# A change to a kernel

A Trainium2 kernel in raw Bass. Each change is traced through the code before it is run; then its result is given, and at the end why.

## The inputs

From the reference program:

~~~python
D_MODEL = 1024
BATCH = 1
SEQ = 512
DEPTH = 1
DEC_BATCH = 8
DEC_SEQ = 1
PAST_LEN = 4096
PAGE_SIZE = 128
D_A = D_MODEL
D_B = D_MODEL
GROUP = 128
CONV_A_W = 31
CONV_B_W = 3
CONV_F_W = 3
D_FF = 2816
D_IN = 2 * D_A + 3 * D_B + 2 * D_MODEL
RMS_EPS = 1e-6
LN_EPS = 1e-5
kernel_name = "hybrid_conformer_shortconv_convffn_step"
_drawn_inputs = setup_inputs
def setup_inputs(seed: int = 0) -> dict:
    key = jax.random.key(seed)
    ks = jax.random.split(key, 24)
    f32 = jnp.float32
    nrm = lambda k, shape, s: (jax.random.normal(k, shape, f32) * s)
    return {
        "x_prompt": nrm(ks[0], (BATCH, SEQ, D_MODEL), 1.0),
        "x_sample": nrm(ks[1], (DEC_BATCH, DEC_SEQ, D_MODEL), 1.0),
        "state_conv_a": nrm(ks[2], (DEPTH, DEC_BATCH, CONV_A_W - 1, D_A), 0.5),
        "state_conv_b": nrm(ks[3], (DEPTH, DEC_BATCH, CONV_B_W - 1, D_B), 0.5),
        "state_conv_ffn": nrm(ks[4], (DEPTH, DEC_BATCH, CONV_F_W - 1, D_FF), 1.0),
        "g_mix": 1.0 + nrm(ks[5], (DEPTH, D_MODEL), 0.02),
        "w_in": nrm(ks[6], (DEPTH, D_MODEL, D_IN), D_MODEL ** -0.5),
        "conv_a_w": nrm(ks[7], (DEPTH, CONV_A_W, D_A), CONV_A_W ** -0.5),
        "conv_a_b": nrm(ks[8], (DEPTH, D_A), 0.02),
        "ln_a_g": 1.0 + nrm(ks[9], (DEPTH, D_A), 0.02),
        "ln_a_b": nrm(ks[10], (DEPTH, D_A), 0.02),
        "w_a_out": nrm(ks[11], (DEPTH, D_A, D_MODEL), D_A ** -0.5),
        "conv_b_w": nrm(ks[12], (DEPTH, CONV_B_W, D_B), CONV_B_W ** -0.5),
        "w_b_out": nrm(ks[13], (DEPTH, D_B, D_MODEL), D_B ** -0.5),
        "w_o": nrm(ks[14], (DEPTH, D_MODEL, D_MODEL), D_MODEL ** -0.5),
        "g_ffn": 1.0 + nrm(ks[15], (DEPTH, D_MODEL), 0.02),
        "w_up": nrm(ks[16], (DEPTH, D_MODEL, 2 * D_FF), D_MODEL ** -0.5),
        "conv_f_w": nrm(ks[17], (DEPTH, CONV_F_W, D_FF), CONV_F_W ** -0.5),
        "w_down": nrm(ks[18], (DEPTH, D_FF, D_MODEL), D_FF ** -0.5),
        "g_final": 1.0 + nrm(ks[19], (D_MODEL,), 0.02),
    }
def setup_inputs(seed=0):
    import zlib
    import numpy as np
    out = dict(_drawn_inputs(seed))
    spreads = {}
    factors = {'conv_a_b': 4.754, 'ln_a_g': 7.707, 'ln_a_b': 8.0, 'g_ffn': 2.911, 'g_final': 2.836}
    for name, (base, spread) in spreads.items():
        noise = np.random.default_rng([zlib.crc32(name.encode()), seed]).standard_normal(out[name].shape)
        drawn = base * np.exp(spread * noise) if base else spread * noise
        out[name] = __import__('jax').numpy.asarray(drawn.astype(out[name].dtype))
    for name, factor in factors.items():
        out[name] = (out[name] * factor).astype(out[name].dtype)
    return out
~~~

## The kernel

This version passes the check below. Parts that the changes do not touch are left out, as marked.

~~~python
from contextlib import ExitStack
import concourse.bass as bass
from concourse import mybir
P = 128
ALU = mybir.AluOpType
ACT = mybir.ActivationFunctionType
F32 = mybir.dt.float32
F32R = mybir.dt.float32r
X = mybir.AxisListType.X
RMS_EPS = 1e-6
LN_EPS = 1e-5
RING = 4
POOL_TAPS = 10
DVE_TAPS = (15, 2, 4)
START = 1
def build(nc, x_prompt, x_sample, state_a, state_b, state_f, g_mix, w_in, conv_a_w, conv_a_b, ln_a_g, ln_a_b,
          w_a_out, conv_b_w, w_b_out, w_o, g_ffn, w_up, conv_f_w, w_down, g_final,
          y_prompt, y_sample, a_prompt, b_prompt, f_prompt, a_sample, b_sample, f_sample):
    _, SEQ, D = x_prompt.shape
    B = x_sample.shape[0]
    WA, WB = conv_a_w.shape[1], conv_b_w.shape[1]
    FF = w_down.shape[1]
    KT = D // P
    FT = FF // P
    N = SEQ + B
    H = N // 2
    PADA, PADB = WA - 1, WB - 1
    TT = SEQ // P
    POOL_N, DVE_N = POOL_TAPS, sum(DVE_TAPS)
    TAP_CUTS = [sum(DVE_TAPS[:j]) for j in range(len(DVE_TAPS) + 1)]
    MIX_N = DVE_TAPS[0]
    assert POOL_N + DVE_N == WA
    assert KT == 8 and FT == 22 and WB == 3 and N % 4 == 0 and H <= 512
    C_WA, C_BA, C_LG, C_LB, C_GM, C_GF, C_WB = 0, WA, WA + 1, WA + 2, WA + 3, WA + 4, WA + 5
    C_SB = C_WB + WB
    NC = C_SB + B * PADB
    CF_W = B * PADB
    NCF = CF_W + WB
    G_MIX, G_B, G_BOUT, G_GATE, G_AOUT, G_O, G_UP = 0, 32, 40, 48, 64, 72, 80
    G_DOWN = G_UP + 2 * FT
    KSPLIT = (6, 6, 5, 5)
    KFIRST = (0, 6, 12, 17)
    S_Q, S_V, S_M, S_H, S_G = 0, 8, 16, 24, 32
    SQUARE_STEPS = {2 + j: (2 * j, 2 * j + 1) for j in range(KT // 2)}
    ROOT_STEP = KT - 1
    with ExitStack() as ctx:
        def sb(name, shape, dt=F32, stack=ctx):
            return stack.enter_context(nc.sbuf_tensor(name, shape, dt))
        def sem(name):
            return ctx.enter_context(nc.semaphore(name))
        ident = sb("ident", [P, P])
# ... lines 52 to 54 left out
        stat = sb("stat", [P, 24])
        raw = sb("raw", [P, RING, KT, P])
        w_hi = sb("w_hi", [P, RING, KT, P], F32R)
        w_lo = sb("w_lo", [P, RING, KT, P], F32R)
        xT = sb("xT", [P, KT, N])
# ... lines 60 to 64 left out
        UW = PADA + N
# ... lines 66 to 68 left out
        FREE = KT * (3 * N + UW) - 2 * (FT - KT) * N
# ... lines 70 to 74 left out
        y = sb("y", [P, TT + 1, D], F32, final)
        gf_row = sb("gf_row", [P, D], F32, final)
        sq_junk = sb("sq_junk", [P, D], F32, final)
        final.close()
        prods = sb("prods", [P, POOL_N - 1, SEQ])
        sb("mid_before_rows", [P, (TT + 3) * D - (POOL_N - 1) * SEQ])
        a_pack = sb("a_pack", [P, (PADA + B) * KT])
        tail_b = sb("tail_b", [P, PADB + B, KT])
        stage = sb("stage", [P, 4, P])
        assert (TT + 3) * D + (PADA + PADB + 2 * B) * KT + 4 * P <= 2 * KT * N and (TT + 3) * D >= (2 * KT - 3) * N
        psum = ctx.enter_context(nc.psum_tensor("psum", [P, 8, 512], F32))
        uf = u[:, :, :].rearrange("p t n -> p (t n)")
        tf = tmp[:, :, :].rearrange("p t n -> p (t n)")
        vf = v[:, :, :].rearrange("p t n -> p (t n)")
        gaf = gate_a[:, :, :].rearrange("p t n -> p (t n)")
        ybf = y_b[:, :, :].rearrange("p t n -> p (t n)")
        x_tok = [vf[:, t * D:(t + 1) * D] for t in range(TT)] + [ybf[0:B, D:2 * D]]
        TOK = [(TT, B)] + [(t, P) for t in range(TT)]
        Y_TOK = [(t, P) for t in range(TT - 1)] + [(TT, B)]
        crow = ybf[0:NC, 0:D]
        rms_inv = gate_a[:, 0, :]
        unit_row = gaf[:, N:N + P]
        diag = [gaf[:, N + (t + 1) * P:N + (t + 2) * P] for t in range(TT + 1)]
        u0 = KT * UW - FREE
        frow = uf[0:NCF, 0:FF]
        rinv = uf[:, u0:u0 + N]
        up_n = uf[:, u0 + N:u0 + 2 * N]
        cst_f = uf[:, u0 + 2 * N:u0 + 2 * N + FT * NCF].rearrange("p (t c) -> p t c", c=NCF)
        s2_at = u0 + 2 * N + FT * NCF
        ssum = uf[:, s2_at:s2_at + N]
        ones = uf[:, s2_at + N:s2_at + N + P]
        y_sq = ssum[:, 0:(TT + 1) * KT].rearrange("p (t n) -> p t n", n=KT)
        assert s2_at + N + P <= KT * UW and FF <= u0 + 2 * N
        tail_f = cst[:, :, :].rearrange("p t c -> p (t c)")[:, 0:(PADB + B) * FT].rearrange("p (r t) -> p r t", t=FT)
        t0, t1, t2 = (tmp[:, k, :] for k in range(3))
        h_tmp = [t0, t1, t2, cx[:, PADB:PADB + N]]
        win = t0[:, 0:B * WA].rearrange("p (b k) -> p b k", k=WA)
        win_w = t1[:, 0:B * WA].rearrange("p (b k) -> p b k", k=WA)
        SH = B * PADA // 2
# ... lines 114 to 118 left out
        ms, rs = stat[:, 0:5], stat[:, 5:10]
# ... lines 120 to 123 left out
        const_set, stat_set, ident_set = sem("const_set"), sem("stat_set"), sem("ident_set")
# ... lines 125 to 129 left out
        xT_half = sem("xT_half")
        hi_done, lo_done, mm_done, evicted = sem("hi_done"), sem("lo_done"), sem("mm_done"), sem("evicted")
        act_hi, act_lo, prod_done = sem("act_hi"), sem("act_lo"), sem("prod_done")
        u_done, prod_in, pool_sum, conv_b, tail_b_done = (sem(n) for n in ("u_done", "prod_in", "pool_sum", "conv_b", "tail_b_done"))
        tap_merged = sem("tap_merged")
        dve_tap = [sem(f"dve_tap{group}") for group in range(len(DVE_TAPS))]
        a_packed, a_turned, a_staged, state_turned, win_done, win_conv, v_done = (
            sem(n) for n in ("a_packed", "a_turned", "a_staged", "state_turned", "win_done", "win_conv", "v_done"))
        sum_zero, vsum_done, mean_done, frow_turned, cst_f_done = (
            sem(n) for n in ("sum_zero", "vsum_done", "mean_done", "frow_turned", "cst_f_done"))
        centred, squared, ssum_done, var_done, var_eps, var_root, rinv_done = (
            sem(n) for n in ("centred", "squared", "ssum_done", "var_done", "var_eps", "var_root", "rinv_done"))
        yb_gated, v_norm, v_sig, v_affine, table_set = (sem(n) for n in ("yb_gated", "v_norm", "v_sig", "v_affine", "table_set"))
        conv_f, fg_tail, silu_done = sem("conv_f"), sem("fg_tail"), sem("silu_done")
        f_turned, f_staged = sem("f_turned"), sem("f_staged")
        y_turned, y_scaled, y_squared, y_sq_set, y_sum, y_stat, y_root, y_inv, y_done = (
            sem(n) for n in ("y_turned", "y_scaled", "y_squared", "y_sq_set", "y_sum", "y_stat", "y_root", "y_inv", "y_done"))
        y_done_sc = sem("y_done_sc")
        old_out, state_out = sem("old_out"), sem("state_out")
        y_out = sem("y_out")
        def out_of(t):
            return t + 3
        def merged(i):
            return i + 3
        def summed(i, k):
            return (POOL_N - 1) * i + k + POOL_N
        def halves(ap):
            return ap.rearrange("p (a b) -> p a b", a=2)
        def tile(t, i, lo=0, hi=None):
            hi = t.shape[2] if hi is None else hi
            return t[:, bass.ds(i, 1), lo:hi].rearrange("p o n -> p (o n)")
        def scal(t, i, c):
            return t[:, bass.ds(i, 1), c:c + 1].rearrange("p o c -> p (o c)")
        def acc(s):
            return psum[:, 2 * (s % 2):2 * (s % 2) + 2, 0:H]
        stat_banks = psum[:, 6:8, 0:H]
        def kview(w, rows=None):
            w = w[0] if rows is None else w[0, rows[0]:rows[1], :]
            return w.rearrange("(k p) n -> p k n", p=P)
        wi = kview(w_in)
        COL = {"a_val": 0, "a_gate": D, "b_B": 2 * D, "b_C": 3 * D, "b_x": 4 * D, "g_A": 5 * D, "g_B": 6 * D}
        block = ctx.enter_context(nc.Block())
        @block.sync
        def _(sp):
            sp.dma_start(x_tok[TT], x_sample.rearrange("b s d -> (b s) d")).then_inc(x_in[TT], 16)
            for t in range(TT):
                if t == TT - 1:
                    for r, n, src in ((C_WA, WA, conv_a_w[0]), (C_BA, 1, conv_a_b), (C_LG, 1, ln_a_g), (C_LB, 1, ln_a_b),
                                      (C_GM, 1, g_mix), (C_GF, 1, g_ffn), (C_WB, WB, conv_b_w[0]),
                                      (C_SB, B * PADB, state_b[0].rearrange("b k c -> (b k) c"))):
                        sp.dma_start(crow[r:r + n, :], src).then_inc(rows_in, 16)
                sp.dma_start(x_tok[t], x_prompt[0, t * P:(t + 1) * P, :]).then_inc(x_in[t], 16)
            def load(g, s, src, k=KT):
                sp.wait_ge(lo_done, g - (RING - 1))
                sp.dma_start(raw[:, s, 0:k, :], src).then_inc(raw_in[s], 16)
            def pairs(first, names, w, it):
                for s in range(4):
                    c = names[s % 2] + (s // 2) * P + 2 * P * it
                    load(first + s, s, w[:, :, bass.ds(c, P)])
            for s in range(RING):
                c = (COL["a_val"], COL["a_gate"])[s % 2] + (s // 2) * P
                sp.dma_start(raw[:, s, :, :], wi[:, :, c:c + P]).then_inc(raw_in[s], 16)
            pairs(G_MIX + 4, (COL["b_C"], COL["b_x"]), wi, 0)
            with sp.Fori(1, KT // 2) as it:
                pairs(G_MIX + 8 * it, (COL["a_val"], COL["a_gate"]), wi, it)
                pairs(G_MIX + 8 * it + 4, (COL["b_C"], COL["b_x"]), wi, it)
            def plain(first, w, col):
                with sp.Fori(0, KT // RING) as it:
                    for s in range(RING):
                        load(first + RING * it + s, s, w[:, :, bass.ds(col + s * P + RING * P * it, P)])
            for old, new in ((state_a, a_sample), (state_b, b_sample), (state_f, f_sample)):
                k = old.shape[2]
                sp.dma_start(new[0, :, 0:k - 1, :], old[0, :, 1:k, :]).then_inc(old_out, 16)
            plain(G_B, wi, COL["b_B"])
            plain(G_BOUT, kview(w_b_out), 0)
            with sp.Fori(0, KT // 2) as it:
                pairs(G_GATE + 4 * it, (COL["g_A"], COL["g_B"]), wi, it)
            plain(G_AOUT, kview(w_a_out), 0)
            plain(G_O, kview(w_o), 0)
            wu = kview(w_up)
            with sp.Fori(0, FT // 2) as it:
                pairs(G_UP + 4 * it, (0, FF), wu, it)
            wd = kview(w_down)
            with sp.Fori(0, KT) as n:
                for s in range(RING):
                    load(G_DOWN + RING * n + s, s,
                         wd[:, KFIRST[s]:KFIRST[s] + KSPLIT[s], bass.ds(P * n, P)], KSPLIT[s])
            for j, (t, n) in enumerate(Y_TOK):
                sp.wait_ge(y_done, j + 1)
                out = y_prompt[0, t * P:(t + 1) * P, :] if t < TT else y_sample.rearrange("b s d -> (b s) d")
                sp.dma_start(out, y[0:n, t, :]).then_inc(y_out, 16)
            sp.wait_ge(y_out, 16 * (TT + 1))
            sp.wait_ge(old_out, 16 * 3)
            sp.wait_ge(state_out, 16 * 8)
        @block.gpsimd
        def _(pool):
            pool.sem_inc(pool_sum, summed(0, 0))
            pool.memset(ident[:, :], 0.0).then_inc(ident_set, 1)
            pool.wait_ge(ident_set, 1)
            pool.affine_select(out=ident[:, :], in_=ident[:, :], compare_op=ALU.not_equal, fill=1.0, base=0,
                               pattern=[[-1, P]], channel_multiplier=1).then_inc(ident_set, 1)
            pool.memset(u[:, :, 0:PADA], 0.0).then_inc(const_set, 1)
            pool.memset(cx[:, 0:PADB], 0.0).then_inc(const_set, 1)
            pool.wait_ge(const_set, 2)
            for k in range(1, KT, 2):
                pool.wait_ge(h_hi, k + 1)
                pool.tensor_tensor(act[:, 2 * k + 1, :], h_tmp[k % 4], act[:, 2 * k, :], ALU.subtract).then_inc(h_lo_odd, 1)
            for i in range(KT):
                part = gate_a[:, i, 0:SEQ]
                for k in range(1, POOL_N):
                    pool.wait_ge(prod_in, POOL_N * i + k + 1)
                    pool.wait_ge(pool_sum, summed(i, k - 1))
                    pool.tensor_tensor(part, part, prods[:, k - 1, :], ALU.add).then_inc(pool_sum, 1)
        @block.scalar
        def _(sc):
            for started in (tail_b_done, win_done, fg_tail, silu_done, y_squared):
                sc.sem_inc(started, START)
            def hi_split(g, s, k=KT, first=False):
                if first:
                    sc.wait_ge(raw_in[s], 16)
                else:
                    sc.wait_ge(raw_in[s], (g - s) * (16 // RING) + 16)
                    sc.wait_ge(mm_done, g - (RING - 1))
                sc.activation(w_hi[:, s, 0:k, :], raw[:, s, 0:k, :], ACT.Copy).then_inc(hi_done, 1)
            def evict(g, s, out, func):
                sc.wait_ge(mm_done, g + 1)
                sc.wait_ge(evicted, out_of(g - 1))
                sc.activation(halves(out), acc(s), func).then_inc(evicted, 1)
            def act_hi_split(out, src, sem_, value, scale=None):
                sc.wait_ge(sem_, value)
                if scale is None:
                    sc.activation(out, src, ACT.Copy).then_inc(act_hi, 1)
                else:
                    sc.activation(out, src, ACT.Copy, scale=scale).then_inc(act_hi, 1)
            sc.wait_ge(stat_set, 1)
            sc.activation(rs, ms, ACT.Sqrt).then_inc(table_set, 1)
            for j, (t, n) in enumerate(TOK):
                sc.wait_ge(x_in[t], 16)
                if j > 0:
                    sc.wait_ge(x_squared, j)
                sc.activation(tf[0:n, 0:D], x_tok[t], ACT.Square, accum_out=stat[0:n, 18 + t:19 + t]).then_inc(x_squared, 1)
                sc.wait_ge(x_mean, j + 1)
                sc.activation(rs[0:n, t:t + 1], ms[0:n, t:t + 1], ACT.Sqrt).then_inc(x_root, 1)
            sc.wait_ge(cst_turned, 1)
            sc.activation(cst[:, :, :], psum[:, 6, 0:KT * NC].rearrange("p (t c) -> p t c", c=NC), ACT.Copy).then_inc(cst_done, 1)
            sc.activation(rms_inv[:, SEQ:N], psum[:, 6, KT * NC:KT * NC + B], ACT.Copy).then_inc(rms_copied, 1)
            sc.wait_ge(x_turned, TT + 1)
            sc.activation(xT[:, 0:KT // 2, SEQ - P:SEQ], psum[:, 2 * (TT % 3), :].rearrange("p (k n) -> p k n", k=4),
                          ACT.Copy).then_inc(xT_half, 1)
            sc.wait_ge(rms_spread, TT + 1)
            sc.activation(rms_inv[:, 0:SEQ], psum[:, 7, 0:SEQ], ACT.Copy).then_inc(rms_copied, 1)
            hi_split(0, 0, first=True)
            for k in range(KT):
# ... lines 283 to 289 left out
            def products(i, first, last):
                for k in range(first, last):
                    if k == 0:
                        sc.wait_ge(u_done, START + i + 1)
                        out = tile(gate_a, i, 0, SEQ)
                    else:
                        sc.wait_ge(pool_sum, summed(i - 1, k))
                        out = prods[:, k - 1, :]
                    sc.activation(out, tile(u, i, k, k + SEQ), ACT.Copy, scale=scal(cst, i, C_WA + k)).then_inc(prod_in, 1)
# ... lines 299 to 317 left out
            def load_state(i):
                src = state_a[0].rearrange("b k c -> (b k) c")[:, i * P:(i + 1) * P]
                sc.dma_start(st_row[i % 2], src.rearrange("(h p) c -> p h c", h=2)).then_inc(state_in[i % 2], 16)
# ... lines 321 to 325 left out
            def state_tile(i):
                sc.wait_ge(state_turned, i + 1)
                if i + 2 < KT:
                    load_state(i + 2)
                if i > 0:
                    sc.wait_ge(win_conv, START + 3 * i)
                sc.activation(win[:, :, 0:PADA], psum[:, 4, 0:B * PADA].rearrange("p (b k) -> p b k", k=PADA),
                              ACT.Copy).then_inc(win_done, 1)
                sc.activation(win[:, :, PADA:WA].rearrange("p b k -> p (b k)"), tile(u, i, PADA + SEQ, UW),
                              ACT.Copy).then_inc(win_done, 1)
            def b_step(i, s):
                state_tile(i)
                sc.wait_ge(pool_sum, summed(KT - 1, POOL_N - 1))
                act_hi_split(tile(mid, 2 * i), t2, evicted, out_of(G_B + i))
                hi_split(G_B + RING + i, s)
# ... lines 341 to 366 left out
            def gate_step(it, s):
                g = G_GATE + RING * it + s
                i = 2 * it + s // 2
                if s % 2 == 0:
                    evict(g, s, tile(gate_a, i), ACT.Sigmoid)
                else:
                    sc.wait_ge(yb_gated, START + i)
                    evict(g, s, t1, ACT.Sigmoid)
                hi_split(g + RING, s)
            def square(t):
                sc.wait_ge(centred, t + 1)
                if t > 0:
                    sc.wait_ge(ssum_done, START + t)
                sc.activation(t0, v[:, t, :], ACT.Square).then_inc(squared, 1)
            def swish(t):
                sc.wait_ge(v_norm, t + 1)
                sc.wait_ge(prod_done, START + t)
                sc.activation(t0, v[:, t, :], ACT.Sigmoid, scale=cst[:, t, C_LG:C_LG + 1],
                              bias=cst[:, t, C_LB:C_LB + 1]).then_inc(v_sig, 1)
                sc.activation(v[:, t, :], v[:, t, :], ACT.Identity, scale=cst[:, t, C_LG:C_LG + 1],
                              bias=cst[:, t, C_LB:C_LB + 1]).then_inc(v_affine, 1)
# ... lines 388 to 416 left out
            with sc.Fori(0, KT // RING) as it:
                for s in range(RING):
                    i = RING * it + s
                    sc.wait_ge(ssum_done, START + KT + i)
                    act_hi_split(tile(mid, 2 * i), tile(xT, i), evicted, out_of(G_O + i), scal(cst, i, C_GF))
                    sc.activation(t0, tile(xT, i), ACT.Square).then_inc(squared, 1)
                    hi_split(G_O + RING + i, s)
            sc.wait_ge(var_eps, 2)
            sc.activation(rinv, rinv, ACT.Sqrt).then_inc(var_root, 1)
            sc.activation(rs, ms, ACT.Silu).then_inc(table_set, 1)
            with sc.Fori(0, FT // 2) as it:
                for s in range(RING):
# ... lines 429 to 431 left out
                    if s % 2 == 0:
                        sc.wait_ge(evicted, out_of(g))
                        sc.activation(tail_f[:, :, bass.ds(i, 1)].rearrange("p r o -> p (r o)"),
                                      cx[:, SEQ:SEQ + PADB + B], ACT.Copy).then_inc(fg_tail, 1)
                        sc.wait_ge(conv_f, START + 6 * i + 6)
                        sc.wait_ge(prod_done, START + 2 * KT + i)
                        sc.activation(t1, t0, ACT.Silu).then_inc(silu_done, 1)
                    else:
                        act_hi_split(tile(act, 2 * i), t2, prod_done, START + 2 * KT + i + 1)
            sc.wait_ge(mm_done, G_DOWN)
            sc.dma_start(gf_row[:, :], g_final.rearrange("(o d) -> o d", o=1).broadcast_to([P, D])).then_inc(gf_in, 16)
            nf, hb = PADB * FT, B // 2
            sc.wait_ge(act_lo, START + S_G + FT)
            for j in range(3):
                sc.wait_ge(f_turned, j + 1)
                n = nf if j == 0 else hb * FT
                sc.activation(f_stage[j][0:n, :], psum[0:n, 4 + j, 0:P], ACT.Copy).then_inc(f_staged, 1)
                sc.wait_ge(f_staged, j + 1)
                if j == 0:
                    sc.dma_start(f_prompt[0, 0].rearrange("r (t c) -> (r t) c", c=P), f_stage[j][0:n, :]).then_inc(state_out, 16)
                else:
                    sc.dma_start(f_sample[0, (j - 1) * hb:j * hb, PADB - 1, :].rearrange("b (t c) -> b t c", c=P),
                                 f_stage[j][0:n, :]).then_inc(state_out, 16)
            sc.activation(rs, ms, ACT.Sqrt).then_inc(table_set, 1)
            def y_square(n, par):
                for t in range(TT + 1):
                    rows = P if t < TT else B
                    src = psum[:, 4 + 2 * par, t * P:(t + 1) * P] if t < TT else psum[0:B, 5 + 2 * par, 0:P]
                    sc.activation(sq_junk[0:rows, t * P:(t + 1) * P], src, ACT.Square,
                                  accum_out=y_sq[0:rows, t, bass.ds(n, 1)]).then_inc(y_squared, 1)
            def down_split(n, s):
                hi_split(G_DOWN + RING * n + RING + s, s, KSPLIT[s])
            sc.wait_ge(y_sq_set, 1)
            for s in range(RING):
                down_split(0, s)
            with sc.Fori(0, KT // 2 - 1) as it:
                for par in range(2):
                    n = 2 * it + par
                    down_split(n + 1, 0)
                    sc.wait_ge(y_scaled, START + 2 * n + 2)
                    sc.wait_ge(y_squared, START + (TT + 1) * n)
                    down_split(n + 1, 1)
                    y_square(n, par)
                    down_split(n + 1, 2)
                    down_split(n + 1, 3)
            for n in (KT - 2, KT - 1):
                sc.wait_ge(y_scaled, START + 2 * n + 2)
                sc.wait_ge(y_squared, START + (TT + 1) * n)
                y_square(n, n % 2)
            sc.wait_ge(y_stat, 1)
            sc.activation(rs, ms, ACT.Sqrt).then_inc(y_root, 1)
            sc.wait_ge(y_inv, 1)
            sc.activation(y[:, TT - 1, :], y[:, TT - 1, :], ACT.Copy, scale=rs[:, TT - 1:TT]).then_inc(y_done_sc, 1)
            sc.wait_ge(y_done_sc, 1)
            sc.dma_start(y_prompt[0, SEQ - P:SEQ, :], y[:, TT - 1, :]).then_inc(y_out, 16)
        @block.vector
        def _(ve):
            for started in (y_scaled, u_done, conv_b, win_conv, vsum_done, ssum_done, yb_gated, prod_done, conv_f, act_lo):
                ve.sem_inc(started, START)
            ve.sem_inc(evicted, out_of(-1))
            ve.sem_inc(tap_merged, merged(-1))
            ve.memset(stat[:, :], 1.0).then_inc(stat_set, 1)
            def lo_split(g, s, k=KT, first=False):
                ve.wait_ge(hi_done, g + 1)
                if not first:
                    ve.wait_ge(mm_done, g - (RING - 1))
                ve.tensor_tensor(w_lo[:, s, 0:k, :], raw[:, s, 0:k, :], w_hi[:, s, 0:k, :], ALU.subtract).then_inc(lo_done, 1)
            def act_lo_split(out, src, hi, a):
                ve.wait_ge(act_hi, a + 1)
                ve.tensor_tensor(out, src, hi, ALU.subtract).then_inc(act_lo, 1)
            def out_of_psum(g, t):
                ve.wait_ge(mm_done, g + 1)
                ve.wait_ge(evicted, out_of(t - 1))
            def copy_xT(j):
                t, n = TOK[j]
                ve.wait_ge(x_turned, j + 1)
                pair = 2 * (j % 3)
                ve.tensor_scalar(xT[:, :, t * P:t * P + n].rearrange("p (b k) n -> p b k n", b=2),
                                 psum[:, pair:pair + 2, :].rearrange("p b (k n) -> p b k n", k=4)[:, :, :, 0:n],
                                 1.0, None, ALU.mult).then_inc(xT_done, 1)
            ve.memset(unit_row, 1.0).then_inc(unit_set, 1)
            ve.wait_ge(ident_set, 2)
            for j, (t, n) in enumerate(TOK):
                ve.wait_ge(x_squared, j + 1)
                ve.tensor_scalar(ms[0:n, t:t + 1], stat[0:n, 18 + t:19 + t], 1.0 / D, RMS_EPS, ALU.mult, ALU.add).then_inc(x_mean, 1)
                if 0 < j < TT:
                    copy_xT(j - 1)
                ve.wait_ge(x_root, j + 1)
                ve.reciprocal(rs[0:n, t:t + 1], rs[0:n, t:t + 1]).then_inc(x_inv, 1)
                ve.wait_ge(x_inv, j + 1)
                ve.tensor_scalar(diag[t][0:n, 0:n], ident[0:n, 0:n], rs[0:n, t:t + 1], None, ALU.mult).then_inc(diag_done, 1)
            copy_xT(TT - 1)
            ve.wait_ge(x_turned, TT + 1)
            ve.tensor_scalar(xT[:, KT // 2:KT, SEQ - P:SEQ], psum[:, 2 * (TT % 3) + 1, :].rearrange("p (k n) -> p k n", k=4),
                             1.0, None, ALU.mult).then_inc(xT_done, 1)
            ve.wait_ge(xT_done, TT + 1)
            ve.wait_ge(xT_half, 1)
# ... lines 529 to 531 left out
            for k in range(KT):
                if k >= 4:
                    ve.wait_ge((h_lo_even, h_lo_odd)[k % 2], k // 2 - 1)
                ve.scalar_tensor_tensor(out=h_tmp[k % 4], in0=xT[:, k, :], scalar=cst[:, k, C_GM:C_GM + 1], in1=rms_inv,
                                        op0=ALU.mult, op1=ALU.mult).then_inc(hg_done, 1)
                if k % 2 == 1:
                    ve.wait_ge(h_hi, k)
                    ve.tensor_tensor(act[:, 2 * k - 1, :], h_tmp[(k - 1) % 4], act[:, 2 * k - 2, :],
                                     ALU.subtract).then_inc(h_lo_even, 1)
            for s in range(RING):
                lo_split(s, s, first=True)
            def mix_taps(i, par, first, last):
                for k in range(first, last):
                    src, w = tile(u, i, POOL_N + k, POOL_N + k + SEQ), scal(cst, i, C_WA + POOL_N + k)
                    out = psum[:, 4 + 2 * par + k % 2, 0:SEQ]
                    if k == 0:
                        ve.wait_ge(u_done, START + i + 1)
                        ve.wait_ge(tap_merged, merged(i - 2))
                        ve.tensor_scalar(out, src, w, scal(cst, i, C_BA), ALU.mult, ALU.add).then_inc(dve_tap[0], 1)
                    elif k == 1:
                        ve.tensor_scalar(out, src, w, None, ALU.mult).then_inc(dve_tap[0], 1)
# ... lines 553 to 574 left out
            def narrow(i, out_main, out_side, w, w_c, state, s_c, done):
                for k in range(WB):
                    wk = scal(w, i, w_c + k)
                    side = cx[:, PADB + SEQ:PADB + N] if k == PADB else \
                        state[:, bass.ds(i, 1), s_c + k:s_c + B * PADB:PADB].rearrange("p o b -> p (o b)")
                    for j, (out, src) in enumerate(((out_main, cx[:, k:k + SEQ]), (out_side, side))):
                        if k == 0:
                            ve.tensor_scalar(out, src, wk, None, ALU.mult).then_inc(done, 1)
                        else:
                            ve.wait_ge(done, START + 6 * i + 2 * k + j - 1)
                            ve.scalar_tensor_tensor(out=out, in0=src, scalar=wk, in1=out, op0=ALU.mult,
                                                    op1=ALU.add).then_inc(done, 1)
# ... lines 587 to 651 left out
            def gate_step(it, s):
                g = G_GATE + RING * it + s
                if s % 2 == 1:
                    i = 2 * it + s // 2
                    ve.wait_ge(evicted, out_of(g))
                    ve.tensor_tensor(tile(y_b, i), tile(y_b, i), t1, ALU.mult).then_inc(yb_gated, 1)
                lo_split(g + RING, s)
            def square_sum(t, at):
                ve.wait_ge(squared, at + t + 1)
                ve.wait_ge(ssum_done, START + at + t)
                ve.tensor_tensor(ssum, ssum, t0, ALU.add).then_inc(ssum_done, 1)
            def root(n, eps):
                ve.wait_ge(var_done, n)
                ve.tensor_scalar(halves(rinv), stat_banks, eps, None, ALU.add).then_inc(var_eps, 1)
                ve.wait_ge(var_root, n)
                ve.reciprocal(rinv, rinv).then_inc(rinv_done, 1)
                ve.wait_ge(rinv_done, n)
# ... lines 669 to 706 left out
            with ve.Fori(0, KT // RING) as it:
                for s in range(RING):
                    i = RING * it + s
                    g = G_O + i
                    out_of_psum(g, g)
                    ve.tensor_tensor(halves(tile(xT, i)), acc(s), halves(tile(xT, i)), ALU.add).then_inc(evicted, 1)
                    ve.wait_ge(act_hi, S_H + i + 1)
                    ve.wait_ge(evicted, out_of(g))
                    ve.scalar_tensor_tensor(out=tile(mid, 2 * i + 1), in0=tile(xT, i), scalar=scal(cst, i, C_GF),
                                            in1=tile(mid, 2 * i), op0=ALU.mult, op1=ALU.subtract).then_inc(act_lo, 1)
                    square_sum(i, KT)
                    lo_split(g + RING, s)
# ... lines 719 to 722 left out
            with ve.Fori(0, FT // 2) as it:
                for s in range(RING):
# ... lines 725 to 727 left out
                    if s % 2 == 0:
                        ve.wait_ge(fg_tail, START + i)
                        ve.wait_ge(conv_f, START + 6 * i)
                        ve.wait_ge(silu_done, START + i)
                        ve.tensor_tensor(halves(cx[:, PADB:PADB + N]), acc(s), halves(rinv), ALU.mult).then_inc(evicted, 1)
                        ve.wait_ge(evicted, out_of(g))
                        narrow(i, t0[:, 0:SEQ], t0[:, SEQ:N], cst_f, CF_W, cst_f, 0, conv_f)
                        lo_split(g + RING, s)
                    else:
                        ve.tensor_tensor(halves(up_n), acc(s), halves(rinv), ALU.mult).then_inc(evicted, 1)
                        ve.wait_ge(evicted, out_of(g))
                        ve.wait_ge(silu_done, START + i + 1)
                        ve.wait_ge(act_lo, START + S_G + i)
                        ve.tensor_tensor(t2, up_n, t1, ALU.mult).then_inc(prod_done, 1)
                        lo_split(g + RING, s)
                        act_lo_split(tile(act, 2 * i + 1), t2, tile(act, 2 * i), S_G + i)
            def down_split(n, s):
                lo_split(G_DOWN + RING * n + RING + s, s, KSPLIT[s])
            def down_out(n, par):
                ve.wait_ge(mm_done, G_DOWN + RING * n + RING)
                ve.wait_ge(evicted, out_of(G_DOWN + n - 1))
                ve.wait_ge(y_turned, START + n)
                ve.tensor_tensor(halves((t0, t1)[par]), acc(par), halves(tile(xT, n)), ALU.add).then_inc(evicted, 1)
            def y_scale(n, par):
                ve.wait_ge(y_turned, START + n + 1)
                at = bass.ds(P * n, P)
                ve.tensor_tensor(y[:, 0:TT, at], psum[:, 4 + 2 * par, :].rearrange("p (t c) -> p t c", c=P),
                                 gf_row[:, at].rearrange("p (o c) -> p o c", o=1).broadcast_to([P, TT, P]),
                                 ALU.mult).then_inc(y_scaled, 1)
                ve.tensor_tensor(y[0:B, TT, at], psum[0:B, 5 + 2 * par, 0:P], gf_row[0:B, at], ALU.mult).then_inc(y_scaled, 1)
            ve.memset(y_sq, 1.0).then_inc(y_sq_set, 1)
            for s in range(RING - 1):
                down_split(0, s)
            down_out(0, 0)
            down_split(0, RING - 1)
            ve.wait_ge(gf_in, 16)
            with ve.Fori(0, KT // 2 - 1) as it:
                for par in range(2):
                    n = 2 * it + par
                    down_split(n + 1, 0)
                    y_scale(n, par)
                    down_split(n + 1, 1)
                    down_split(n + 1, 2)
                    down_out(n + 1, 1 - par)
                    down_split(n + 1, 3)
            y_scale(KT - 2, 0)
            down_out(KT - 1, 1)
            y_scale(KT - 1, 1)
            ve.wait_ge(y_squared, START + (TT + 1) * KT)
            ve.tensor_reduce(stat[:, 18:18 + TT + 1], y_sq, X, ALU.add).then_inc(y_sum, 1)
            ve.wait_ge(y_sum, 1)
            ve.tensor_scalar(ms, stat[:, 18:18 + TT + 1], 1.0 / D, RMS_EPS, ALU.mult, ALU.add).then_inc(y_stat, 1)
            ve.wait_ge(y_root, 1)
            ve.reciprocal(rs, rs).then_inc(y_inv, 1)
            ve.wait_ge(y_inv, 1)
            ve.wait_ge(y_scaled, START + 2 * KT)
            for t, n in Y_TOK:
                ve.tensor_scalar(y[0:n, t, :], y[0:n, t, :], rs[0:n, t:t + 1], None, ALU.mult).then_inc(y_done, 1)
        @block.tensor
        def _(pe):
            pe.sem_inc(y_turned, START)
            def spread_rms(j):
                t, n = TOK[j]
                pe.wait_ge(diag_done, j + 1)
                out = psum[:, 7, t * P:(t + 1) * P] if t < TT else psum[:, 6, KT * NC:KT * NC + B]
                pe.matmul(out, unit_row[0:n, :], diag[t][0:n, 0:n], start=True, stop=True).then_inc(rms_spread, 1)
            pe.wait_ge(ident_set, 2)
            pe.wait_ge(unit_set, 1)
            for j, (t, n) in enumerate(TOK):
                pe.wait_ge(x_in[t], 16)
                if j >= 3:
                    pe.wait_ge(xT_done, j - 2)
                for k in range(KT):
                    last = pe.transpose(psum[:, 2 * (j % 3) + k // 4, (k % 4) * P:(k % 4) * P + n],
                                        x_tok[t][:, k * P:(k + 1) * P], ident[0:n, 0:n])
                last.then_inc(x_turned, 1)
                if j > 0:
                    spread_rms(j - 1)
                if j == TT - 1:
                    pe.wait_ge(rows_in, 16 * 8)
                    for k in range(KT):
                        last = pe.transpose(psum[:, 6, k * NC:(k + 1) * NC], crow[:, k * P:(k + 1) * P], ident[0:NC, 0:NC])
                    last.then_inc(cst_turned, 1)
            spread_rms(TT)
            def hi_pass(s, rhs, a, j, k, start):
                for part in range(2):
                    for h in range(2):
                        pe.matmul(a[:, h, :], w_hi[:, s, j, :], rhs[:, 2 * k + part, h * H:(h + 1) * H],
                                  start=start and part == 0, stop=False)
            def lo_pass(s, rhs, a, j, k, stop):
                for h in range(2):
                    last = pe.matmul(a[:, h, :], w_lo[:, s, j, :], rhs[:, 2 * k, h * H:(h + 1) * H], start=False, stop=stop)
                return last
            def unit(g, s, rhs, t=None, dst=None, ks=range(KT), first=True, final=True, done=None,
                     midway=None):
                t = g if t is None else t
                dst = s if dst is None else dst
                if first:
                    pe.wait_ge(evicted, out_of(t - 2))
                pe.wait_ge(hi_done, g + 1)
                a = psum[:, 2 * (dst % 2):2 * (dst % 2) + 2, 0:H]
                end = len(ks) - 1
                for j, k in enumerate(ks):
                    if j == end:
                        pe.wait_ge(lo_done, g + 1)
                        for jj in range(end):
                            lo_pass(s, rhs, a, jj, ks[jj], False)
# ... lines 835 to 838 left out
                    hi_pass(s, rhs, a, j, k, first and j == 0)
                lo_pass(s, rhs, a, end, ks[end], final).then_inc(mm_done, 1)
            def first_units():
                a = [psum[:, 2 * s:2 * s + 2, 0:H] for s in range(2)]
# ... lines 843 to 855 left out
            def mean_over_features(src):
                for h in range(2):
                    last = pe.matmul(psum[:, 6 + h, 0:H], ones, src[:, h * H:(h + 1) * H], start=True, stop=True)
                return last
            def tiles_from(a):
                return lambda k: (act_lo, START + a + 1 + k)
# ... lines 862 to 867 left out
            def b_unit(i, s):
                unit(G_B + i, s, act)
                pe.wait_ge(state_in[i % 2], 16 * (i // 2) + 16)
                pe.wait_ge(win_done, START + 2 * i)
                for h in range(2):
                    last = pe.transpose(psum[:, 4, h * SH:(h + 1) * SH], st_row[i % 2][:, h, :], ident[0:SH, 0:SH])
                last.then_inc(state_turned, 1)
# ... lines 875 to 887 left out
            def mean():
                pe.wait_ge(vsum_done, START + KT)
                pe.wait_ge(sum_zero, 3)
                mean_over_features(vsum).then_inc(mean_done, 1)
            def variance():
                pe.wait_ge(ssum_done, START + KT)
                pe.wait_ge(centred, KT)
                mean_over_features(ssum).then_inc(var_done, 1)
            for step in range(KT):
                unit(G_GATE + step, step % RING, act, midway={min(SQUARE_STEPS): mean, ROOT_STEP: variance}.get(step))
                if step == min(SQUARE_STEPS) + 1:
                    pe.wait_ge(frows_in, 32)
                    pe.wait_ge(win_done, START + 2 * KT)
                    for k in range(FT):
                        last = pe.transpose(psum[:, 4, k * NCF:(k + 1) * NCF], frow[:, k * P:(k + 1) * P], ident[0:NCF, 0:NCF])
                    last.then_inc(frow_turned, 1)
            with pe.Fori(KT // RING, 2 * KT // RING) as it:
                for s in range(RING):
# ... lines 906 to 910 left out
            def mean_square():
                pe.wait_ge(ssum_done, START + 2 * KT)
                mean_over_features(ssum).then_inc(var_done, 1)
# ... lines 914 to 922 left out
            for j, (c, n) in enumerate(((0, nf), (nf, hb), (nf + hb, hb))):
                if j == 2:
                    pe.wait_ge(var_eps, 2)
                pe.transpose(psum[0:n, 4 + j, 0:P], tail[:, c:c + n], ident[:, :]).then_inc(f_turned, 1)
            def turn(n, par):
                pe.wait_ge(evicted, out_of(G_DOWN + n))
                src = (t0, t1)[par]
                for t in range(TT):
                    pe.transpose(psum[:, 4 + 2 * par, t * P:(t + 1) * P], src[:, t * P:(t + 1) * P], ident[:, :])
                pe.transpose(psum[0:B, 5 + 2 * par, 0:P], src[:, SEQ:N], ident[:, :]).then_inc(y_turned, 1)
            def down(n, par, turned=None):
                for s in range(RING):
                    unit(G_DOWN + RING * n + s, s, act, t=G_DOWN + n, dst=par,
                         ks=range(KFIRST[s], KFIRST[s] + KSPLIT[s]), first=s == 0, final=s == RING - 1,
                         done=tiles_from(S_G))
                    if s == 0 and turned is not None:
                        turn(turned, 1 - par)
            down(0, 0)
            pe.wait_ge(f_staged, 3)
            with pe.Fori(0, KT // 2 - 1) as it:
                for par in range(2):
                    pe.wait_ge(y_scaled, START + 4 * it)
                    pe.wait_ge(y_squared, START + 2 * (TT + 1) * it)
                    down(2 * it + 1 + par, 1 - par, 2 * it + par)
            pe.wait_ge(y_scaled, START + 2 * (KT - 3))
            pe.wait_ge(y_squared, START + (TT + 1) * (KT - 3))
            down(KT - 1, 1, KT - 2)
            pe.wait_ge(y_scaled, START + 2 * (KT - 2))
            pe.wait_ge(y_squared, START + (TT + 1) * (KT - 2))
            turn(KT - 1, 1)
_INS = ['x_prompt', 'x_sample', 'state_conv_a', 'state_conv_b', 'state_conv_ffn', 'g_mix', 'w_in', 'conv_a_w',
        'conv_a_b', 'ln_a_g', 'ln_a_b', 'w_a_out', 'conv_b_w', 'w_b_out', 'w_o', 'g_ffn', 'w_up', 'conv_f_w',
        'w_down', 'g_final']
def kernel(**inputs):
    import numpy as np
    import concourse.bacc as bacc
    from concourse import mybir as mb
    from concourse.bass_utils import run_bass_kernel_spmd
    nc = bacc.Bacc("TRN2", target_bir_lowering=False, num_devices=1)
    arrays, args = {}, []
    for name in _INS:
        a = np.ascontiguousarray(inputs[name])
        arrays[f"in_{name}"] = a
        args.append(nc.dram_tensor(f"in_{name}", a.shape, mb.dt.from_np(a.dtype), kind="ExternalInput").ap())
    batch, seq, d = inputs["x_prompt"].shape
    depth, dec, pad_a, d_a = inputs["state_conv_a"].shape
    _, _, pad_b, d_b = inputs["state_conv_b"].shape
    _, _, pad_f, d_ff = inputs["state_conv_ffn"].shape
    outs = [(batch, seq, d), tuple(inputs["x_sample"].shape), (depth, batch, pad_a, d_a), (depth, batch, pad_b, d_b),
            (depth, batch, pad_f, d_ff), (depth, dec, pad_a, d_a), (depth, dec, pad_b, d_b), (depth, dec, pad_f, d_ff)]
    for i, shape in enumerate(outs):
        args.append(nc.dram_tensor(f"out_{i}", shape, mb.dt.float32, kind="ExternalOutput").ap())
# ... lines 975 to 978 left out
~~~

## The check

Each version is built for the chip and then run in the instruction-level simulator with its race detector on. The run must end, and the outputs must be finite and agree with the reference within bounds. A version can fail by a data race, a semaphore race, a deadlock, NaN or inf, wrong values, a read of memory that it has not written, or a refusal by the build. The simulator fills memory that was never written with NaN and refuses most reads of bytes that still belong to an earlier tile.

## Change 1, to the kernel above

~~~diff
--- before.py
+++ after.py
@@ -90,7 +90,6 @@
         ybf = y_b[:, :, :].rearrange("p t n -> p (t n)")
         x_tok = [vf[:, t * D:(t + 1) * D] for t in range(TT)] + [ybf[0:B, D:2 * D]]
         TOK = [(TT, B)] + [(t, P) for t in range(TT)]
-        Y_TOK = [(t, P) for t in range(TT - 1)] + [(TT, B)]
         crow = ybf[0:NC, 0:D]
         rms_inv = gate_a[:, 0, :]
         unit_row = gaf[:, N:N + P]
@@ -145,6 +144,7 @@
         y_turned, y_scaled, y_squared, y_sq_set, y_sum, y_stat, y_root, y_inv, y_done = (
             sem(n) for n in ("y_turned", "y_scaled", "y_squared", "y_sq_set", "y_sum", "y_stat", "y_root", "y_inv", "y_done"))
         y_done_sc = sem("y_done_sc")
+        last_part, last_out, last_turned = sem("last_part"), sem("last_out"), sem("last_turned")
         old_out, state_out = sem("old_out"), sem("state_out")
         y_out = sem("y_out")
         def out_of(t):
@@ -163,6 +163,13 @@
         def acc(s):
             return psum[:, 2 * (s % 2):2 * (s % 2) + 2, 0:H]
         stat_banks = psum[:, 6:8, 0:H]
+        N0 = 2 * P
+        LAST = [(0, N0), (N0, N)]
+        def last_acc(part):
+            lo, hi = LAST[part]
+            return psum[:, 2 + part, 0:hi - lo]
+        def last_tile(t):
+            return psum[0:P if t < TT else B, (6, 7, 4, 5, 7)[t], 0:P]
         def kview(w, rows=None):
             w = w[0] if rows is None else w[0, rows[0]:rows[1], :]
             return w.rearrange("(k p) n -> p k n", p=P)
@@ -214,10 +221,9 @@
                 for s in range(RING):
                     load(G_DOWN + RING * n + s, s,
                          wd[:, KFIRST[s]:KFIRST[s] + KSPLIT[s], bass.ds(P * n, P)], KSPLIT[s])
-            for j, (t, n) in enumerate(Y_TOK):
-                sp.wait_ge(y_done, j + 1)
-                out = y_prompt[0, t * P:(t + 1) * P, :] if t < TT else y_sample.rearrange("b s d -> (b s) d")
-                sp.dma_start(out, y[0:n, t, :]).then_inc(y_out, 16)
+            for t in range(TT):
+                sp.wait_ge(y_done, t + 1)
+                sp.dma_start(y_prompt[0, t * P:(t + 1) * P, :], y[:, t, :]).then_inc(y_out, 16)
             sp.wait_ge(y_out, 16 * (TT + 1))
             sp.wait_ge(old_out, 16 * 3)
             sp.wait_ge(state_out, 16 * 8)
@@ -474,16 +480,23 @@
                     y_square(n, par)
                     down_split(n + 1, 2)
                     down_split(n + 1, 3)
-            for n in (KT - 2, KT - 1):
-                sc.wait_ge(y_scaled, START + 2 * n + 2)
-                sc.wait_ge(y_squared, START + (TT + 1) * n)
-                y_square(n, n % 2)
-            sc.wait_ge(y_stat, 1)
-            sc.activation(rs, ms, ACT.Sqrt).then_inc(y_root, 1)
-            sc.wait_ge(y_inv, 1)
-            sc.activation(y[:, TT - 1, :], y[:, TT - 1, :], ACT.Copy, scale=rs[:, TT - 1:TT]).then_inc(y_done_sc, 1)
+            sc.wait_ge(y_scaled, START + 2 * (KT - 2) + 2)
+            sc.wait_ge(y_squared, START + (TT + 1) * (KT - 2))
+            y_square(KT - 2, 0)
+            sc.wait_ge(y_squared, START + (TT + 1) * (KT - 1))
+            for part, (lo, hi) in enumerate(((0, 2), (2, TT + 1))):
+                for t in range(lo, hi):
+                    rows = P if t < TT else B
+                    sc.wait_ge(last_turned, t + 1)
+                    sc.activation(sq_junk[0:rows, t * P:(t + 1) * P], last_tile(t), ACT.Square,
+                                  accum_out=y_sq[0:rows, t, KT - 1:KT]).then_inc(y_squared, 1)
+                sc.wait_ge(y_stat, part + 1)
+                sc.activation(rs[:, lo:hi], ms[:, lo:hi], ACT.Sqrt).then_inc(y_root, 1)
+            sc.wait_ge(y_inv, 2)
+            sc.wait_ge(y_scaled, START + 2 * (KT - 1) + TT + 1)
+            sc.activation(y[0:B, TT, :], y[0:B, TT, :], ACT.Copy, scale=rs[0:B, TT:TT + 1]).then_inc(y_done_sc, 1)
             sc.wait_ge(y_done_sc, 1)
-            sc.dma_start(y_prompt[0, SEQ - P:SEQ, :], y[:, TT - 1, :]).then_inc(y_out, 16)
+            sc.dma_start(y_sample.rearrange("b s d -> (b s) d"), y[0:B, TT, :]).then_inc(y_out, 16)
         @block.vector
         def _(ve):
             for started in (y_scaled, u_done, conv_b, win_conv, vsum_done, ssum_done, yb_gated, prod_done, conv_f, act_lo):
@@ -771,18 +784,36 @@
                     down_out(n + 1, 1 - par)
                     down_split(n + 1, 3)
             y_scale(KT - 2, 0)
-            down_out(KT - 1, 1)
-            y_scale(KT - 1, 1)
-            ve.wait_ge(y_squared, START + (TT + 1) * KT)
-            ve.tensor_reduce(stat[:, 18:18 + TT + 1], y_sq, X, ALU.add).then_inc(y_sum, 1)
-            ve.wait_ge(y_sum, 1)
-            ve.tensor_scalar(ms, stat[:, 18:18 + TT + 1], 1.0 / D, RMS_EPS, ALU.mult, ALU.add).then_inc(y_stat, 1)
-            ve.wait_ge(y_root, 1)
-            ve.reciprocal(rs, rs).then_inc(y_inv, 1)
-            ve.wait_ge(y_inv, 1)
-            ve.wait_ge(y_scaled, START + 2 * KT)
-            for t, n in Y_TOK:
-                ve.tensor_scalar(y[0:n, t, :], y[0:n, t, :], rs[0:n, t:t + 1], None, ALU.mult).then_inc(y_done, 1)
+            def last_out_of(part, lo, hi):
+                at = LAST[part][0]
+                ve.wait_ge(last_part, part + 1)
+                ve.tensor_tensor(t1[:, lo:hi], last_acc(part)[:, lo - at:hi - at], xT[:, KT - 1, lo:hi], ALU.add).then_inc(last_out, 1)
+            def last_scale(t):
+                n = P if t < TT else B
+                ve.wait_ge(y_squared, START + (TT + 1) * (KT - 1) + t + 1)
+                ve.tensor_tensor(y[0:n, t, D - P:D], last_tile(t), gf_row[0:n, D - P:D], ALU.mult).then_inc(y_scaled, 1)
+            def last_root(n, lo, hi):
+                ve.wait_ge(y_squared, START + (TT + 1) * (KT - 1) + hi)
+                ve.tensor_reduce(stat[:, 18 + lo:18 + hi], y_sq[:, lo:hi, :], X, ALU.add).then_inc(y_sum, 1)
+                ve.wait_ge(y_sum, n)
+                ve.tensor_scalar(ms[:, lo:hi], stat[:, 18 + lo:18 + hi], 1.0 / D, RMS_EPS, ALU.mult, ALU.add).then_inc(y_stat, 1)
+                last_scale(hi - 1)
+                ve.wait_ge(y_root, n)
+                ve.reciprocal(rs[:, lo:hi], rs[:, lo:hi]).then_inc(y_inv, 1)
+                ve.wait_ge(y_inv, n)
+                ve.wait_ge(y_scaled, START + 2 * (KT - 1) + hi)
+            last_out_of(0, 0, N0)
+            last_scale(0)
+            last_root(1, 0, 2)
+            for t in (0, 1):
+                ve.tensor_scalar(y[:, t, :], y[:, t, :], rs[:, t:t + 1], None, ALU.mult).then_inc(y_done, 1)
+            last_out_of(1, N0, N0 + P)
+            last_out_of(1, N0 + P, N)
+            last_scale(2)
+            last_scale(3)
+            last_root(2, 2, TT + 1)
+            for t in (2, 3):
+                ve.tensor_scalar(y[:, t, :], y[:, t, :], rs[:, t:t + 1], None, ALU.mult).then_inc(y_done, 1)
         @block.tensor
         def _(pe):
             pe.sem_inc(y_turned, START)
@@ -946,10 +977,38 @@
                     down(2 * it + 1 + par, 1 - par, 2 * it + par)
             pe.wait_ge(y_scaled, START + 2 * (KT - 3))
             pe.wait_ge(y_squared, START + (TT + 1) * (KT - 3))
-            down(KT - 1, 1, KT - 2)
-            pe.wait_ge(y_scaled, START + 2 * (KT - 2))
-            pe.wait_ge(y_squared, START + (TT + 1) * (KT - 2))
-            turn(KT - 1, 1)
+            def turn_last(tiles):
+                for t in tiles:
+                    lo, hi = t * P, min((t + 1) * P, N)
+                    pe.transpose(last_tile(t), t1[:, lo:hi], ident[:, :]).then_inc(last_turned, 1)
+            pe.wait_ge(evicted, out_of(G_DOWN + KT - 3))
+            for part, (lo, hi) in enumerate(LAST):
+                for s in range(RING):
+                    g = G_DOWN + RING * (KT - 1) + s
+                    pe.wait_ge(hi_done, g + 1)
+                    for j in range(KSPLIT[s]):
+                        k = KFIRST[s] + j
+                        for x in range(2):
+                            pe.matmul(last_acc(part), w_hi[:, s, j, :], act[:, 2 * k + x, lo:hi],
+                                      start=s == 0 and j == 0 and x == 0, stop=False)
+                    if s == 0 and part == 0:
+                        turn(KT - 2, 0)
+                    if s == 0 and part == 1:
+                        pe.wait_ge(last_out, 1)
+                        pe.wait_ge(y_scaled, START + 2 * (KT - 2))
+                        pe.wait_ge(y_squared, START + (TT + 1) * (KT - 2))
+                        turn_last((0, 1))
+                    pe.wait_ge(lo_done, g + 1)
+                    for j in range(KSPLIT[s]):
+                        last = pe.matmul(last_acc(part), w_lo[:, s, j, :], act[:, 2 * (KFIRST[s] + j), lo:hi], start=False,
+                                         stop=s == RING - 1 and j == KSPLIT[s] - 1)
+                last.then_inc(last_part, 1)
+            pe.wait_ge(y_scaled, START + 2 * (KT - 1))
+            pe.wait_ge(y_squared, START + (TT + 1) * (KT - 1))
+            pe.wait_ge(last_out, 2)
+            turn_last((2,))
+            pe.wait_ge(last_out, 3)
+            turn_last((3, TT))
 _INS = ['x_prompt', 'x_sample', 'state_conv_a', 'state_conv_b', 'state_conv_ffn', 'g_mix', 'w_in', 'conv_a_w',
         'conv_a_b', 'ln_a_g', 'ln_a_b', 'w_a_out', 'conv_b_w', 'w_b_out', 'w_o', 'g_ffn', 'w_up', 'conv_f_w',
         'w_down', 'g_final']
~~~

### Trace

1. The hunks in order, with B=8, N=520, D=1024, KT=8, TT=4, START=1:
   - `Y_TOK` goes.
   - Semaphores `last_part`, `last_out` and `last_turned` are new.
   - `LAST` = (0,256),(256,520). `last_acc(part)` is bank 2+part. `last_tile(t)` is bank 6,7,4,5,7 for t=0..4.
   - The sync queue stores y tiles 0..3 in order of `y_done`.
   - The scalar tail takes feature tile 6 by `y_square(6, 0)`, then five single-tile squares, two Sqrt steps, and the scale and store of the sample row.
   - The vector tail replaces `down_out(7)`, `y_scale(7)` and the single root with partial versions.
   - The tensor tail replaces `down(7)` and `turn(7)` with two column parts and `turn_last`.

2. Names. The two printed uses of `Y_TOK` are both replaced. `last_part`, `last_out` and `last_turned` are only read inside the engine functions, never assigned there, so closures resolve. The loop variable `x` on the tensor queue does not touch `X`. Closed.

3. Removed waits. `down(7)` waited `evicted >= out_of(G_DOWN+5)`. The new code waits `out_of(G_DOWN + KT - 3)`, the same value. `mm_done` no longer counts units G_DOWN+28..31. Who needs them? The last `lo_split`/`hi_split` is g=G_DOWN+31, from `down_split(6,3)`, and waits `mm_done >= G_DOWN+28`, which ends with feature tile 6. The only waiter beyond that was `down_out(7)`, removed. `evicted` for tile 7 was waited on only by `turn(7)`, also removed. The omitted `done` lines of `unit` guard activation tiles. Feature tiles 0..6 have already read all 22 of them on this queue.

4. Accumulators. Bank 2 takes columns 0:256 (256 fp32) and bank 3 takes 256:520 (264 fp32); both fit in 512. The first matmul of each part has start true and covers the whole range; all others have start false. Terms are w_hi times act[2k] and act[2k+1], and w_lo times act[2k], for KSPLIT 6+6+5+5=22 tiles from KFIRST. These match `hi_pass` and `lo_pass`. Each part waits `hi_done` and `lo_done` at g+1, and no later split overwrites the slots. Does a transpose disturb an open group? `turn(6,0)` goes to banks 4,5 while bank 2 is open; tiles 0,1 go to banks 6,7 while bank 3 is open. The Trainium skill, on PSUM, says a first-matmul clear reaches only its own bank, so the sums stand.

5. `turn(6,0)`. It waits `evicted >= out_of(G_DOWN+6)`. The last loop trip on the vector queue is n=5, par=1, with `down_out(6,0)`, which writes t0 from banks 0,1. It needs `mm_done` G_DOWN+28 and `y_turned` START+6, both produced before the final code. Banks 4,5 held tile 4; the retained waits START+10 and START+25 cover its scale and square. `y_turned` becomes START+7, releasing `y_scale(6,0)`, and `y_scaled` reaches START+14.

6. t1. `last_out_of(0,0,256)` writes t1[:,0:256] after `last_part >= 1`. The former reader is `turn(5,1)`. It was queued before `turn(6)`, whose increment the vector queue already waited for. Later writes to 256:384 and 384:520 do not overlap the reads of 0:256. Slices of `last_acc(1)` are 0:128 and 128:264, with t1 and xT columns 256:384 and 384:520. Widths agree.

7. Tiles 0,1 are turned after the first hi matmuls of part 1. Waits: `last_out` 1, `y_scaled` START+12, `y_squared` START+30. Tile 5 adds scales to START+12 and squares to START+30, so banks 6,7 are free. These waits need nothing from part 1, so no cycle arises. `last_turned` goes to 1, then 2.

8. Scalar, first part. Squares of feature tile 6 reach START+35. The scalar queue waits for that value before reusing `sq_junk`. Tile 0 square gives START+36 and tile 1 START+37. The vector queue's `last_scale(0)` waits START+36, so the two engines do not read bank 6 together. `last_root(1,0,2)` waits START+37, reduces into stat[:,18:20], waits `y_sum` 1, writes ms[:,0:2], and raises `y_stat` to 1. It scales tile 1 (START+16), waits `y_root` 1, takes the reciprocal, then waits `y_inv` 1 and `y_scaled` START+16. The scalar Sqrt needs `y_stat` 1 only. All are met; y tiles 0,1 then raise `y_done` to 1 and 2.

9. Is bank 7 overwritten by tile 4 while tile 1 is still read? `turn_last((3, TT))` waits `last_out` 3. That increment follows, on the vector queue, the wait for `y_scaled` START+16 (scale of tile 1 complete) and for `y_squared` START+37 (its square complete). Both readers are ordered before the write.

10. Bank 4 for tile 2 waits START+14 and START+35, covering both readers of feature tile 6. Bank 5 for tile 3 falls under the same waits. While ACT or DVE reads bank 4, the tensor engine writes 5 and 7: separate banks. `last_out_of(1,...)` reads bank 3 only after `last_part` 2, when matmuls there have ended. While it reads bank 2, the tensor engine works on banks 3, 6 and 7.

11. Second part, counted. `last_out` 2 releases tile 2 (`last_turned` 3); `last_out` 3 releases tiles 3 and 4 (4 and 5). Both additions are queued before `last_scale(2)`, so that wait cannot block its own supply. Squares give START+38, 39, 40, matching `last_scale(2)`, `last_scale(3)` and `last_root(2,2,5)`. `y_sum`, `y_stat`, `y_root` and `y_inv` reach 2. Scales reach START+17, 18, 19; both the vector and scalar queues wait for START+19.

12. Unwritten memory? `last_tile(4)` covers 8 partitions; its transpose of t1[:,512:520] produces 8 by 128. y_sq rows 8..127 of t=4 hold 1.0 from the memset. The ms and rs slices 2:5 are then written on all partitions. y columns 896:1024 are written for all five tiles before the final scales, and the earlier columns by `y_scale(0..6)`. All sources have writers.

13. Outputs. Sync sends four DMAs on `y_done` 1..4. Scalar scales y[0:8,4,:] with rs[:,4:5] after `y_inv` 2, waits `y_done_sc`, then stores. `y_out` totals 80, equal to 16*(TT+1). Each counter that the tail raises, other than `y_out`, is raised by one engine in order, and that one is waited on only at its total.

14. Operand legality. Transposes are fp32 into PSUM from SBUF as before; DVE takes one PSUM and one SBUF input; ACT reads PSUM with an SBUF accumulator output. The fp32r moving widths 256 and 264 sit beside the former 260. Nothing new in kind.

15. Weighing. No fault was found. The riskiest access is the reuse of bank 7 by the sample tile, closed by `ve.wait_ge(y_scaled, START + 2 * (KT - 1) + hi)` ahead of the `last_out` increments that `pe.wait_ge(last_out, 3)` needs. The forecast is a pass, with some doubt left for builder rules that the printed lines do not show.

Verdict before the run: it passes the check (chance of passing: 90 in 100).

### Result

The version passed the check. It also gave the right result on a Trainium2 chip.

## Why change 1 passed

A near version failed with a data race:

~~~text
PsumBankConflict: PSUM bank conflict (core 0): Activation READ(psum) and the earlier PE WRITE(psum) both use PSUM bank 6, partitions 0-31, and nothing orders them: the earlier instruction is PE instruction #7095 and engine Activation is only synchronized with PE instructions through #7094.
Prior Instruction I-8745 :  PE Matmult out=[dt.float32@psum_set+3200:[[4096, 128], [1, 128]]] in=[dt.float32@ident_set:[[128, 128], [1, 128]], dt.float32@tmp_set+648:[[1560, 128], [1, 128]]] start_tensor_calc=True stop_tensor_calc=True is_transpose=True tile_size=(128, 128) tile_position=(0, 0)  update:S[last_turned]++1
[cut]
~~~

From that version to this one (the hunks that bear on the fault; one other is left out):

~~~diff
--- before.py
+++ after.py
@@ -170,7 +170,5 @@
             return psum[:, 2 + part, 0:hi - lo]
         def last_tile(t):
-            if t == TT:
-                return psum[0:B, 5, 0:P]
-            return psum[:, (6, 4)[t // 2], (t % 2) * P:(t % 2 + 1) * P]
+            return psum[0:P if t < TT else B, (6, 7, 4, 5, 7)[t], 0:P]
         def kview(w, rows=None):
             w = w[0] if rows is None else w[0, rows[0]:rows[1], :]
@@ -791,31 +789,28 @@
                 ve.wait_ge(last_part, part + 1)
                 ve.tensor_tensor(t1[:, lo:hi], last_acc(part)[:, lo - at:hi - at], xT[:, KT - 1, lo:hi], ALU.add).then_inc(last_out, 1)
-            def last_scale(turned, out, src, w):
-                ve.wait_ge(last_turned, turned)
-                ve.tensor_tensor(out, src, w, ALU.mult).then_inc(y_scaled, 1)
-            def last_root(n, lo, hi, squares):
-                ve.wait_ge(y_squared, START + (TT + 1) * (KT - 1) + squares)
+            def last_scale(t):
+                n = P if t < TT else B
+                ve.wait_ge(y_squared, START + (TT + 1) * (KT - 1) + t + 1)
+                ve.tensor_tensor(y[0:n, t, D - P:D], last_tile(t), gf_row[0:n, D - P:D], ALU.mult).then_inc(y_scaled, 1)
+            def last_root(n, lo, hi):
+                ve.wait_ge(y_squared, START + (TT + 1) * (KT - 1) + hi)
                 ve.tensor_reduce(stat[:, 18 + lo:18 + hi], y_sq[:, lo:hi, :], X, ALU.add).then_inc(y_sum, 1)
                 ve.wait_ge(y_sum, n)
                 ve.tensor_scalar(ms[:, lo:hi], stat[:, 18 + lo:18 + hi], 1.0 / D, RMS_EPS, ALU.mult, ALU.add).then_inc(y_stat, 1)
+                last_scale(hi - 1)
                 ve.wait_ge(y_root, n)
                 ve.reciprocal(rs[:, lo:hi], rs[:, lo:hi]).then_inc(y_inv, 1)
                 ve.wait_ge(y_inv, n)
-            def pair(ap):
-                return ap.rearrange("p (t c) -> p t c", c=P)
-            end = slice(D - P, D)
-            gf_end = gf_row[:, end].rearrange("p (o c) -> p o c", o=1).broadcast_to([P, 2, P])
+                ve.wait_ge(y_scaled, START + 2 * (KT - 1) + hi)
             last_out_of(0, 0, N0)
-            last_scale(2, y[:, 0:2, end], pair(psum[:, 6, 0:2 * P]), gf_end)
-            last_root(1, 0, 2, 2)
-            ve.wait_ge(y_scaled, START + 2 * (KT - 1) + 1)
+            last_scale(0)
+            last_root(1, 0, 2)
             for t in (0, 1):
                 ve.tensor_scalar(y[:, t, :], y[:, t, :], rs[:, t:t + 1], None, ALU.mult).then_inc(y_done, 1)
             last_out_of(1, N0, N0 + P)
             last_out_of(1, N0 + P, N)
-            last_scale(TT + 1, y[:, 2:4, end], pair(psum[:, 4, 0:2 * P]), gf_end)
-            last_scale(TT + 1, y[0:B, TT, end], psum[0:B, 5, 0:P], gf_row[0:B, end])
-            last_root(2, 2, TT + 1, TT + 1)
-            ve.wait_ge(y_scaled, START + 2 * (KT - 1) + 3)
+            last_scale(2)
+            last_scale(3)
+            last_root(2, 2, TT + 1)
             for t in (2, 3):
                 ve.tensor_scalar(y[:, t, :], y[:, t, :], rs[:, t:t + 1], None, ALU.mult).then_inc(y_done, 1)
~~~

The easiest place to break was the tail's hand-off from tensor engine to scalar engine. The scalar queue squares a tile as soon as `sc.wait_ge(last_turned, t + 1)` is met, while the tensor queue is already writing the next transpose.

`last_tile` keeps this safe with `(6, 7, 4, 5, 7)[t]`: neighbouring tiles use different banks. The near version put tiles 0 and 1 both in bank 6. Its message shows this: the write at `psum_set+3200` is element 3072 + 128, so bank 6, second 128 columns, and `tmp_set+648` is t1 at column 128, so tile 1. Activation was ordered only through #7094, likely tile 0's transpose. The message cuts off before the reader, likely tile 0's Square.

The rule comes from the message and agrees with the Trainium skill on PSUM: two engines on one bank and quadrant must be ordered, even at disjoint columns.

Another changed line is `ve.wait_ge(y_squared, START + (TT + 1) * (KT - 1) + t + 1)`. It orders the vector read after the scalar read of the same bank. The near version waited only on `last_turned` there, which likely left a second conflict (not run to that point).

Bank 7's reuse by the sample tile is closed by the waits for START+16 and START+37 ahead of `last_out` 3.

The trace in hindsight. The forecast was right. Steps 7 to 10 decided it: separate banks for tiles 0 and 1, the vector scale after the square (START+36 for tile 0), and bank 7 free before tile 4. Step 10 is false in "While it reads bank 2, the tensor engine works on banks 3, 6 and 7": `turn_last((0, 1))` waits `last_out` 1, which is raised by that very read, so only bank 3 is written meanwhile. The conclusion stands. The recount of the other tail values agrees: `y_scaled` START+14 to START+19, `y_squared` START+35 to START+40, `y_out` 80. The build's acceptance settles the doubt in step 15 about builder rules. Step 3 leaves the omitted `done` lines of `unit` open.

To carry over. When a tail is split so that one engine consumes each PSUM tile while the tensor engine writes the next, check that neighbouring tiles lie in different banks or different quadrants, and that two reading engines of one bank and quadrant are ordered, as here by a semaphore raised after the first read.
